# A change to a kernel

A Trainium2 kernel in raw Bass. Each change is traced through the code before it is run; then its result is given, and at the end why.

## The inputs

From the reference program:

~~~python
D_MODEL = 1024
BATCH = 1
SEQ = 512
DEPTH = 2
GRID_W = 64
WIN_ROWS = 8
WIN_COLS = 16
NA_HEADS = 16
NA_HEAD_DIM = D_MODEL // NA_HEADS
DIFF_HEADS = 8
DIFF_HEAD_DIM = D_MODEL // (2 * DIFF_HEADS)
Q_BLOCK = 128
N_BUCKETS = 32
MAX_DISTANCE = 128
N_GROUPS = 4
EXPERTS_PER_GROUP = 4
N_EXPERTS = N_GROUPS * EXPERTS_PER_GROUP
TOP_K_INNER = 2
D_EXPERT = 512
MOE_BLOCK = 256
N_MIXERS = 2
N_NA_LAYERS = (DEPTH + 1) // 2
N_DIFF_LAYERS = DEPTH // 2
RMS_EPS = 1e-6
kernel_name = 'hybrid_natten_diffattn_hmoe_encoder'
_drawn_inputs = setup_inputs
def setup_inputs(seed: int = 0) -> dict:
    key = jax.random.key(seed)
    ks = jax.random.split(key, 26)
    f32 = jnp.float32
    D = D_MODEL
    def nrm(k, shape, scale):
        return jax.random.normal(k, shape, f32) * scale
    return {
        'x': nrm(ks[0], (BATCH, SEQ, D), 1.0),
        'mix_norm_g': 1.0 + nrm(ks[1], (DEPTH, D), 0.02),
        'ffn_norm_g': 1.0 + nrm(ks[2], (DEPTH, D), 0.02),
        'na_w_qkv': nrm(ks[3], (N_NA_LAYERS, D, 3 * D), D ** -0.5),
        'na_w_o': nrm(ks[4], (N_NA_LAYERS, D, D), D ** -0.5),
        'na_q_g': 1.0 + nrm(ks[5], (N_NA_LAYERS, NA_HEAD_DIM), 0.02),
        'na_k_g': 1.0 + nrm(ks[6], (N_NA_LAYERS, NA_HEAD_DIM), 0.02),
        'na_rpb': nrm(ks[7], (N_NA_LAYERS, NA_HEADS, 2 * WIN_ROWS - 1, 2 * WIN_COLS - 1), 0.1),
        'diff_w_qkv': nrm(ks[8], (N_DIFF_LAYERS, D, 3 * D), D ** -0.5),
        'diff_w_o': nrm(ks[9], (N_DIFF_LAYERS, D, D), D ** -0.5),
        'diff_q_g': 1.0 + nrm(ks[10], (N_DIFF_LAYERS, DIFF_HEAD_DIM), 0.02),
        'diff_k_g': 1.0 + nrm(ks[11], (N_DIFF_LAYERS, DIFF_HEAD_DIM), 0.02),
        'diff_lq1': nrm(ks[12], (N_DIFF_LAYERS, DIFF_HEAD_DIM), 0.1),
        'diff_lk1': nrm(ks[13], (N_DIFF_LAYERS, DIFF_HEAD_DIM), 0.1),
        'diff_lq2': nrm(ks[14], (N_DIFF_LAYERS, DIFF_HEAD_DIM), 0.1),
        'diff_lk2': nrm(ks[15], (N_DIFF_LAYERS, DIFF_HEAD_DIM), 0.1),
        'diff_subln_g': 1.0 + nrm(ks[16], (N_DIFF_LAYERS, 2 * DIFF_HEAD_DIM), 0.02),
        'rel_bias': nrm(ks[17], (N_BUCKETS, DIFF_HEADS), 0.1),
        'router_group_w': nrm(ks[18], (DEPTH, D, N_GROUPS), D ** -0.5),
        'router_group_b': nrm(ks[19], (DEPTH, N_GROUPS), 0.01),
        'router_expert_w': nrm(ks[20], (DEPTH, D, N_EXPERTS), D ** -0.5),
        'router_expert_b': nrm(ks[21], (DEPTH, N_EXPERTS), 0.01),
        'moe_w_gate': nrm(ks[22], (DEPTH, N_EXPERTS, D, D_EXPERT), D ** -0.5),
        'moe_w_up': nrm(ks[23], (DEPTH, N_EXPERTS, D, D_EXPERT), D ** -0.5),
        'moe_w_down': nrm(ks[24], (DEPTH, N_EXPERTS, D_EXPERT, D), D_EXPERT ** -0.5),
    }
def setup_inputs(seed=0):
    import zlib
    import numpy as np
    out = dict(_drawn_inputs(seed))
    spreads = {}
    factors = {'na_k_g': 2.792,
     'diff_k_g': 2.886,
     'diff_lq2': 5.484,
     'diff_subln_g': 2.852,
     'router_group_b': 2.847}
    for name, (base, spread) in spreads.items():
        noise = np.random.default_rng([zlib.crc32(name.encode()), seed]).standard_normal(out[name].shape)
        drawn = base * np.exp(spread * noise) if base else spread * noise
        out[name] = __import__('jax').numpy.asarray(drawn.astype(out[name].dtype))
    for name, factor in factors.items():
        out[name] = (out[name] * factor).astype(out[name].dtype)
    return out
~~~

## The kernel

This version passes the check below. Parts that the changes do not touch are left out, as marked.

~~~python
import math
from collections import namedtuple
from contextlib import ExitStack, contextmanager
import numpy as np
import concourse.bass as bass
from concourse import mybir
ALU = mybir.AluOpType
ACT = mybir.ActivationFunctionType
F32 = mybir.dt.float32
F32R = mybir.dt.float32r
I32 = mybir.dt.int32
AX_X = mybir.AxisListType.X
P = 128
D = 1024
SEQ = 512
TT = SEQ // P
KD = D // P
CH = 512
GRID_W = 64
ROWS = SEQ // GRID_W
WIN_ROWS, WIN_COLS = 8, 16
# ... lines 22 to 24 left out
DIFF_HEADS = 8
N_BUCKETS, MAX_DISTANCE = 32, 128
# ... lines 27 to 32 left out
N_PARAM = 16
# ... lines 34 to 63 left out
def constants():
# ... lines 65 to 77 left out
    for n, (q0, k0) in enumerate([(0, 0), (GRID_W - TILE_COLS, GRID_W - 2 * TILE_COLS)]):
# ... lines 79 to 81 left out
        seen = (k[None, :] >= start[:, None]) & (k[None, :] < start[:, None] + WIN_COLS)
        part("mask")[:, 256 * n:256 * (n + 1)] = np.where(seen, 0, FAR)[::-1]
# ... lines 84 to 87 left out
class Seen:
    def __init__(self):
        self.n, self.extra = {}, {}
    def now(self, name):
        n = self.n.get(name, 0)
        return n + self.extra[name] if name in self.extra else n
    def next(self, name):
        n = self.now(name)
# ... lines 96 to 98 left out
    def turns(self, i, times, per):
        start = dict(self.n)
        self.extra = {k: i * v for k, v in per.items()}
        yield
        self.extra = {}
        for k in set(start) | set(self.n) | set(per):
            had = self.n.get(k, 0) - start.get(k, 0)
            assert had == per.get(k, 0), (k, had, per.get(k, 0))
            self.n[k] = start.get(k, 0) + per.get(k, 0) * times
Further = namedtuple("Further", "slots hits rows rows_read xg xT_full xT w w_used up silu hid hT_full hT "
                     "y_full y y_written y_got step one")
def build(nc, x_in, mix_g, ffn_g, na_qkv, na_o, na_qg, na_kg, na_rpb, df_qkv, df_o, df_qg, df_kg,
          lq1, lk1, lq2, lk2, subln_g, rel_bias, rg_w, rg_b, re_w, re_b, w_gate, w_up, w_down,
          const_in, bucket_in, out):
    with ExitStack() as ctx:
        def sb(name, shape, dt=F32):
            return ctx.enter_context(nc.sbuf_tensor(name, shape, dt))
# ... lines 116 to 125 left out
        def sem(name):
            return ctx.enter_context(nc.semaphore(name))
# ... lines 128 to 130 left out
        dist_bias = scratch("dist_bias", [DIFF_HEADS, 2 * SEQ])
# ... lines 132 to 135 left out
        wring = sb_with_twin("wring", [P, 3, KD * CH])
        qkv = sb_with_twin("qkv", [P, TT, 3 * D])
        hT = sb_with_twin("hT", [P, KD, SEQ])
# ... lines 139 to 147 left out
        wr = sb("wr", [P, KD, 20])
# ... lines 149 to 195 left out
        ident, before, ones, iota, mask = (view(n) for n in ("ident", "before", "ones", "iota", "mask"))
# ... lines 197 to 207 left out
        sq = work[:, 0:1024].rearrange("p (u n) -> p u n", u=2)
        xg = work[:, 0:1024]
        xT = work[:, 1024:2048].rearrange("p (k n) -> p k n", k=KD)
        xT_low = qkT[:].rearrange("p a n -> p (a n)").rearrange("p (k n) -> p k n", k=KD)
# ... lines 212 to 216 left out
        flat = qkv[:].rearrange("p t n -> p (t n)")
        y_got = flat[:, 0:8 * D].rearrange("p (t a n) -> p t a n", t=TT, a=2)
        w_up_hi = flat[:, 0:2 * KD * CH].rearrange("p (s n) -> p s n", s=2)
        w_over = flat[:, 0:3 * KD * CH].rearrange("p (s n) -> p s n", s=3)
        table = qkv[0:NG, :, D:D + 4 * TAB_R]
        flat_bias = bias[:].rearrange("p a n -> p (a n)")
        bkt = flat_bias[0:N_BUCKETS, 0:2 * SEQ]
        rpb_sb = flat_bias[0:NG, 1024:1024 + 465].rearrange("p (r c) -> p r c", r=2 * WIN_ROWS - 1)
        relb = flat_bias[0:N_BUCKETS, 1504:1504 + DIFF_HEADS]
        lvec = flat_bias[:, 1520:1520 + 4 * HD].rearrange("p (a n) -> p a n", a=4)
        lprod = o_sb[:, 0:2, 0:HD]
        dist_sb = qkT[0:DIFF_HEADS].rearrange("p a n -> p (a n)")
        psum = ctx.enter_context(nc.psum_tensor("psum", [P, 8, CH], F32))
        def bank(b, w=CH):
            return psum[:, b, 0:w]
        const_loaded, param_loaded = sem("const_loaded"), sem("param_loaded")
        x_loaded = [sem(f"x_loaded_{t}") for t in range(TT)]
        x_in_order, gain_loaded, router_loaded = sem("x_in_order"), sem("gain_loaded"), sem("router_loaded")
        squared, rstd_ready, h_ready = sem("squared"), sem("rstd_ready"), sem("h_ready")
        lam_sums, lam_exps, gains_scaled = sem("lam_sums"), sem("lam_exps"), sem("gains_scaled")
# ... lines 237 to 242 stand in the diff
        chunk_done = [sem(f"chunk_done_{s}") for s in range(3)]
        bank_full = [sem(f"bank_full_{b}") for b in range(8)]
        bank_read = [sem(f"bank_read_{b}") for b in range(8)]
        sq_ready, sq_read, norms_ready = sem("sq_ready"), sem("sq_read"), sem("norms_ready")
        qkv_ready = sem("qkv_ready")
        stage_ready = sem("stage_ready")
        q_full, k_full, oT_full = sem("q_full"), sem("k_full"), sem("oT_full")
        qT_ready, kT_ready, oT_ready = sem("qT_ready"), sem("kT_ready"), sem("oT_ready")
        scores_full, scores_taken = sem("scores_full"), sem("scores_taken")
        pT_full = [sem(f"pT_full_{n}") for n in range(2)]
        pT_taken = [sem(f"pT_taken_{n}") for n in range(2)]
        v_full, v_taken = sem("v_full"), sem("v_taken")
        v_staged, probs_ready = sem("v_staged"), sem("probs_ready")
        bias_loaded = [sem(f"bias_loaded_{n}") for n in range(4)]
        bias_masked, max_ready = sem("bias_masked"), sem("max_ready")
# ... lines 258 to 273 left out
        def qkv_use(layer, s, i):
            return per_layer[s] * layer + 1 + i
# ... lines 276 to 285 left out
        def w_cols(s):
            return wring[:, s, :].rearrange("p (k n) -> p k n", k=KD)
        w_hi = work[:, 1024:5120].rearrange("p (b n) -> p b n", b=2)
        h_tiles = h[:].rearrange("p t (k n) -> p t k n", k=KD)
        def half_chunk(s, b):
            return wring[:, s, b * 2048:(b + 1) * 2048]
        def chunk_of(layer, c):
            return (c % 3, qkv_use(layer, c % 3, c // 3)) if c < 6 else (c - 6, out_use(layer, c - 6))
        def w_rows(s):
            return wring[:, s, :].rearrange("p (k n) -> p k n", k=KF)
        qkv_w, out_w = [na_qkv[0], df_qkv[0]], [na_o[0], df_o[0]]
# ... lines 297 to 301 left out
        def _(sp):
            def load(s, use, src, k):
                if not (isinstance(use, int) and use == 1):
                    sp.wait_ge(chunk_done[s], use - 1)
                for b in range(2):
                    dst = wring[:, s, b * 2048:(b + 1) * 2048].rearrange("p (k n) -> p k n", k=k // 2)
                    sp.dma_start(dst, src[:, b * (k // 2):(b + 1) * (k // 2), :]).then_inc(w_loaded[s][b], 16)
            def cols(w, c):
                return w.rearrange("(k p) n -> p k n", p=P)[:, :, c * CH:(c + 1) * CH]
# ... lines 311 to 313 left out
                for n in range(2):
                    head = 2 * j + n
                    if head >= 4:
                        sp.wait_ge(max_ready, head - 3)
                    for masked, a, w, first in ((0, 0, 256, 0), (1, 256, 384, -TILE_COLS), (0, 640, 256, -TILE_COLS)):
                        at = (masked * NG + head) * ROWS * TAB_R + (first + COFF_PAD) * ROWS
                        sp.dma_start(na_bias[head % 4][:, a:a + w],
                                     bass.AP(rpb_table.tensor, at, [[ROWS, TILE_COLS], [TAB_R, ROWS], [1, w]])
                                     ).then_inc(bias_loaded[head % 4], 16)
            def bias_head(j):
                n = j % 2
                sp.wait_ge(max_ready, NG if j < 2 else NG + TT * (j - 1))
                sp.dma_start(bias[:, n, :], bass.AP(dist_bias.tensor, j * 2 * SEQ, [[1, P], [1, BIAS_W]])
                             ).then_inc(bias_loaded[n], 16)
            perm = x_in[0].rearrange("(r c) d -> c r d", c=GRID_W)
# ... lines 329 to 334 stand in the diff
                for b in range(2):
                    sp.dma_start(gcol[b * HD:(b + 1) * HD, n:n + 1],
                                 g[0].rearrange("(d o) -> d o", o=1)).then_inc(param_loaded, 16)
            sp.dma_start(gcol[:, 4:5], subln_g[0].rearrange("(d o) -> d o", o=1)).then_inc(param_loaded, 16)
            for n, v in enumerate((lq1, lk1, lq2, lk2)):
                sp.dma_start(lvec[:, n, :], v.to_broadcast([P, HD])).then_inc(param_loaded, 16)
            sp.dma_start(rpb_sb, na_rpb[0]).then_inc(param_loaded, 16)
            for layer in range(2):
                for i in range(2):
# ... lines 344 to 350 stand in the diff
                if layer == 0:
                    sp.wait_ge(table_written, 48)
                    bias_pair(0)
                for s in range(2):
                    load(s, out_use(layer, s), cols(out_w[layer], s), KD)
                if layer == 0:
                    sp.wait_ge(chunk_done[2], qkv_use(0, 2, 1))
                    for j in range(1, PAIRS):
                        bias_pair(j)
                else:
                    for j in range(DIFF_HEADS):
                        bias_head(j)
                def load_up(e):
                    load(0, expert_use(layer, 0, e), expert(w_gate[layer], e), KD)
                    load(1, expert_use(layer, 1, e), expert(w_up[layer], e), KD)
                def load_down(e):
                    load(2, expert_use(layer, 2, e), expert(w_down[layer], e), KF)
# ... lines 368 to 370 left out
                with sp.Fori(0, NE - 2) as i:
# ... lines 372 to 374 left out
                with sp.If(fullest(sp, layer) > P):
                    with sp.Fori(0, NE) as e:
                        sp.wait_ge(mo[layer].w_used, e + 1)
                        for n, (w, k) in enumerate(((w_gate, KD), (w_up, KD), (w_down, KF))):
# ... lines 379 to 385 left out
        def _(pool):
            seen = Seen()
            def link(ins):
                ins.then_inc(pool_step, 1)
                pool.wait_ge(pool_step, seen.next(pool_step) + 1)
# ... lines 391 to 395 left out
            def stage_heads(j, steps_before):
                if not (isinstance(j, int) and j + steps_before == 0):
                    pool.wait_ge(kT_ready, j + steps_before)
                for s in range(2):
                    pool.tensor_tensor(
                        stage[:, s].rearrange("p t (g d) -> p t g d", g=2),
                        qkv[:, :, bass.ds(j * P + s * D, P)].rearrange("p t (g d) -> p t g d", g=2),
                        rqk[:, :, s, bass.ds(2 * j, 2)].unsqueeze(3).to_broadcast([P, TT, 2, HD]),
                        ALU.mult).then_inc(stage_ready, 1)
            def stage_values(j, m, first=False):
                if not first:
                    pool.wait_ge(oT_full, j - 1)
                pool.tensor_copy(na_v[:, m], qkv[:, :, bass.ds(j * P + 2 * D, P)]).then_inc(v_staged, 1)
# ... lines 409 to 423 left out
            pool.wait_ge(param_loaded, 16 * N_PARAM)
# ... lines 425 to 434 left out
            pool.wait_ge(dist_built, 1)
            pool.dma_start(dist_bias, dist_sb).then_inc(table_written, 16)
            pool.wait_ge(const_loaded, 16)
            for layer in range(2):
# ... lines 439 to 442 left out
                if layer == 0:
# ... lines 444 to 449 left out
                    with pool.Fori(0, PAIRS // 2 - 1) as i:
# ... lines 451 to 456 left out
                else:
                    for j in range(3):
                        stage_heads(j, PAIRS)
                    with pool.Fori(0, PAIRS - 3) as i:
# ... lines 461 to 468 left out
                def gather(e):
                    if not isinstance(e, int):
                        pool.wait_ge(xT_ready, e + NE * layer)
                    pool.tensor_copy(tok_one[:], tok_row[:, bass.ds(e, 1)]).then_inc(pool_step, 1)
                    pool.wait_ge(pool_step, seen.next(pool_step) + 1)
                    pool.sem_inc(pool_waited, 1)
# ... lines 475 to 477 left out
                with pool.Fori(0, NE - 1) as i, seen.turns(i, NE - 1, {pool_step: 1}):
                    gather(i + 1)
                with pool.If(fullest(pool, layer) > P):
                    pool.wait_ge(mo[layer].rows, 1)
                    with pool.Fori(0, NE) as e:
                        with pool.Fori(0, MORE) as b:
# ... lines 484 to 488 left out
                            pool.sem_inc(pool_waited, 1)
# ... lines 490 to 510 left out
        def _(act):
            seen = Seen()
            def full(b):
                act.wait_ge(bank_full[b], seen.next(bank_full[b]) + 1)
            def read(b, ins):
                ins.then_inc(bank_read[b], 1)
                seen.next(bank_read[b])
            def both(**times):
                return {k: n for b, n in times.items() for k in (bank_full[int(b[1:])], bank_read[int(b[1:])])}
# ... lines 520 to 526 left out
            def w_high(layer, c, b):
                s, use = chunk_of(layer, c)
                act.wait_ge(w_loaded[s][b], use * 16)
                if c:
# ... lines 531 to 533 left out
                    else:
                        act.wait_ge(chunk_done[last[0]], last[1])
                act.activation(rounded(w_hi[:, b]), half_chunk(s, b), ACT.Copy).then_inc(w_hi_ready, 1)
            def norm_and_turn(n, square_ready, write=False):
                for t in range(TT + 1):
                    if t < TT:
                        act.wait_ge(*square_ready(t))
                        act.activation(h[:, t, :], x[:, t, :], ACT.Square, accum_out=sumsq[:, t:t + 1]).then_inc(squared, 1)
                    for u in {0: (), TT: (TT - 2, TT - 1)}.get(t, (t - 2,) if t > 1 else ()):
                        for b in range(2):
                            at = 2 * (u % 2) + b
                            full(at)
                            dst, src = hT[:, 4 * b:4 * b + 4, u * P:(u + 1) * P], bank(at).rearrange("p (k n) -> p k n", k=4)
                            if write:
                                read(at, act.activation(dst, src, ACT.Copy))
                            else:
                                act.activation(rounded(dst), src, ACT.Copy).then_inc(hT_hi_ready, 1)
                                seen.next(bank_read[at])
# ... lines 552 to 555 left out
            def copy_qT(layer, j, m):
                act.wait_ge(q_full, j + (PAIRS * layer + 1))
                act.activation(qk_of[layer][m][:, 0, :].rearrange("p (t n) -> p t n", t=TT), tiles_reversed(0), ACT.Copy,
                               scale=gcol[:, 2 * layer:2 * layer + 1]).then_inc(qT_ready, 1)
            def copy_pT(dst, n, count):
                act.wait_ge(pT_full[n], count)
                act.activation(dst, bank((1, 6)[n], dst.shape[-1]), ACT.Copy).then_inc(pT_taken[n], 1)
            def copy_oT(layer, j):
                act.wait_ge(oT_full, j + (PAIRS * layer + 1))
                dst = oT[:, bass.ds(j, 1), :].rearrange("p o n -> p (o n)")
                if layer == 0:
                    act.activation(dst.rearrange("p (r t c) -> p t c r", r=ROWS, t=TT),
                                   tiles_reversed(7).rearrange("p t (c r) -> p t c r", r=ROWS), ACT.Copy
                                   ).then_inc(oT_ready, 1)
                else:
                    act.activation(dst.rearrange("p (t n) -> p t n", t=TT), tiles_reversed(0), ACT.Copy,
# ... lines 572 to 574 left out
            for layer in range(2):
                norm_and_turn(2 * layer, (lambda t: (x_loaded[t], 16)) if layer == 0 else (lambda t: (x_done, t + 1)))
                act.wait_ge(h_ready, TT * (2 * layer + 1))
                load_gain(ffn_g[layer])
                if layer == 0:
                    w_high(0, 0, 0)
                    w_high(0, 0, 1)
                    act.wait_ge(param_loaded, 16 * N_PARAM)
                    for n, f in ((0, HD ** -0.5), (2, HD ** -0.5), (4, 1.0 - LAMBDA_INIT)):
                        act.activation(gcol[:, n:n + 1], gcol[:, n:n + 1], ACT.Copy, scale=f).then_inc(gains_scaled, 1)
                    act.wait_ge(lam_sums, 2)
                    act.activation(lam[:, 2:4], lam[:, 0:2], ACT.Exp).then_inc(lam_exps, 1)
                    act.wait_ge(gains_scaled, 3)
                for c in range(6):
                    if c < 5:
                        w_high(layer, c + 1, 0)
# ... lines 591 to 604 stand in the diff
                act.sem_inc(qkv_ready, 1)
                if layer == 0:
                    def copies(j, n, back=False):
                        for t in (0, 2):
                            act.wait_ge(pT_full[0], j * 4 + (2 * n + t // 2 + 1))
                            dst = p_turned(n, t)
                            act.activation(dst, bank(1, dst.shape[1] * P).rearrange("p (k n) -> p k n", n=P), ACT.Copy
                                           ).then_inc(pT_taken[0], 1)
                    def step(j, m, first=False, second=False, last=False):
                        for n in range(2):
                            if n == 0:
                                if not last:
                                    copy_qT(0, j + 1, 1 - m)
                                if not first:
                                    copies(j - 1, 1)
# ... lines 620 to 631 left out
                    with act.Fori(0, PAIRS // 2 - 2) as i:
# ... lines 633 to 638 left out
                else:
                    def copy_tile(j, t):
                        copy_pT(df_pT[:, t % 2, :], t % 2, j * 2 + (4 * PAIRS + t // 2 + 1))
                    def step(j, m, first=False, second=False, last=False):
                        for t in range(TT):
                            if t >= 2:
                                copy_tile(j, t - 2)
                            elif not first:
# ... lines 647 to 659 left out
                    with act.Fori(0, PAIRS // 2 - 2) as i:
# ... lines 661 to 669 left out
                for t in range(TT):
                    act.activation(rounded(h_tiles[:, t]), oT[:, :, t * P:(t + 1) * P], ACT.Copy
# ... lines 672 to 686 left out
                def silu_of(e):
                    act.wait_ge(chunk_done[0], expert_use(layer, 0, e))
                    act.activation(silu, bank(0), ACT.Silu).then_inc(silu_ready, 1)
                def results(e):
                    act.wait_ge(y_written, e * 16 + (NE * 16 * layer + 16))
                    full(2)
                    read(2, act.activation(y_sb[:, 0:CH], bank(2), ACT.Copy))
                    act.wait_ge(chunk_done[2], expert_use(layer, 2, e))
                    read(3, act.activation(y_sb[:, CH:D], bank(3), ACT.Copy))
                    act.wait_ge(bank_read[3], seen.now(bank_read[3]))
                    act.dma_start(y_rows[bass.ds(e * P, P)], y_sb).then_inc(y_written, 16)
                def copy_hidT():
                    full(1)
                    read(1, act.activation(hidT.rearrange("p k n -> p (k n)"), bank(1), ACT.Copy))
                def up_high(s, e):
                    for b in range(2):
                        act.wait_ge(w_loaded[s][b], (e + (per_layer[s] * (layer + 1) - NE + 1)) * 16)
                        act.activation(rounded(w_up_hi[:, s, b * 2048:(b + 1) * 2048]), half_chunk(s, b), ACT.Copy
                                       ).then_inc(up_hi_ready, 1)
                def xT_high(e):
                    for b in range(2):
                        act.wait_ge(x_turned, e * 2 + (2 * NE * layer + b + 1))
                        act.activation(rounded(xT[:, 4 * b:4 * b + 4, :].rearrange("p k n -> p (k n)")), bank(4 + b),
                                       ACT.Copy).then_inc(xT_hi_ready, 1)
# ... lines 711 to 719 left out
                if layer == 0:
                    act.sem_inc(y_written, 16)
# ... lines 722 to 725 left out
                per = both(b1=1, b2=1) | {bank_read[3]: 1}
                with act.Fori(0, NE - 2) as i, seen.turns(i, NE - 2, per):
# ... lines 728 to 730 left out
                with act.If(fullest(act, layer) > P):
                    act.sem_inc(mo[layer].y_written, 16)
                    with act.Fori(0, NE) as e:
                        with act.Fori(0, MORE) as b:
# ... lines 735 to 738 left out
                            act.activation(hidT.rearrange("p k n -> p (k n)"), bank(2), ACT.Copy
                                           ).then_inc(mo[layer].hT, 1)
                            act.wait_ge(mo[layer].y_full, q + 1)
                            act.activation(y_sb[:, 0:CH], bank(3), ACT.Copy)
                            act.activation(y_sb[:, CH:D], bank(7), ACT.Copy).then_inc(mo[layer].y, 1)
# ... lines 744 to 751 left out
        def _(dve):
            seen = Seen()
            def link(ins, step=dve_step):
                ins.then_inc(step, 1)
                dve.wait_ge(step, seen.next(step) + 1)
            def full(b, alone=False):
                dve.wait_ge(bank_full[b], seen.next(bank_full[b]) + 1)
                if alone:
                    dve.sem_inc(dve_waited, 1)
            def read(b, ins):
                ins.then_inc(bank_read[b], 1)
                seen.next(bank_read[b])
# ... lines 764 to 768 left out
            def hT_low(layer, t):
                for b in range(2):
                    at = 2 * (t % 2) + b
                    dve.wait_ge(hT_hi_ready, 8 * layer + 2 * t + b + 1)
                    dve.tensor_tensor(rounded(h_tiles[:, t, 4 * b:4 * b + 4]), bank(at).rearrange("p (k n) -> p k n", k=4),
                                      read_rounded(hT[:, 4 * b:4 * b + 4, t * P:(t + 1) * P]), ALU.subtract).then_inc(bank_read[at], 1)
# ... lines 775 to 780 left out
            def copy_kT(layer, j, m):
                dve.wait_ge(k_full, j + (PAIRS * layer + 1))
                dve.tensor_scalar(qk_of[layer][m][:, 1, :], bank(0), gcol[:, 2 * layer + 1:2 * layer + 2], None,
                                  ALU.mult).then_inc(kT_ready, 1)
            def bc(v, n):
                return v.unsqueeze(2).to_broadcast([P, v.shape[1], n])
            dve.sem_inc(sq_read, 2)
            for t in range(TT):
                norm(0, t)
                if t > 1:
                    hT_low(0, t - 2)
            hT_low(0, 2)
            hT_low(0, 3)
            w_low(0, 0, 0)
            w_low(0, 0, 1)
            dve.wait_ge(param_loaded, 16 * N_PARAM)
# ... lines 797 to 807 stand in the diff
            for layer in range(2):
                for c in range(6):
                    if c < 5:
                        w_low(layer, c + 1, 0)
                    for t in range(TT if c < 4 else 0):
                        dve.wait_ge(sq_ready, 16 * layer + 4 * c + t + 1)
                        dve.tensor_reduce(ss[:, t].rearrange("p s g -> p (s g)")[:, 8 * c:8 * c + 8],
                                          sq[:, t % 2, :].rearrange("p (g d) -> p g d", g=8), AX_X, ALU.add
# ... lines 816 to 821 stand in the diff
                        dve.tensor_scalar(flat_ss, flat_ss, 1.0 / HD, EPS, ALU.mult, ALU.add).then_inc(norms_ready, 1)
                if layer == 0:
                    def scores(j, m, n, first):
                        for t in range(TT):
                            a, z = SCORE_AT[t], SCORE_AT[t + 1]
                            if t == 0:
                                dve.wait_ge(bias_masked, j * 2 + (n + 1))
                                if not first:
                                    dve.wait_ge(pT_full[1], j * 4 + (2 * n - 2))
                            dve.wait_ge(scores_full, j * 8 + (4 * n + t + 1))
                            dve.sem_inc(dve_waited, 1)
                            dve.tensor_tensor_reduce(
                                na_s[:, n, a:z], bank(2 + t, z - a), na_bias[2 * m + n][:, BIAS_AT[t]:BIAS_AT[t] + z - a],
                                1.0, LOWEST, ALU.add, ALU.max, top[:, n, t:t + 1]).then_inc(scores_taken, 1)
                        dve.wait_ge(scores_taken, j * 8 + (4 * n + 4))
                        dve.tensor_scalar(ntop[:, n, :], top[:, n, :], -1.0, None, ALU.mult).then_inc(max_ready, 1)
# ... lines 838 to 863 left out
                    with dve.Fori(0, PAIRS // 2 - 2) as i, seen.turns(i, PAIRS // 2 - 2, {dve_step: 4}):
# ... lines 865 to 869 left out
                else:
# ... lines 871 to 879 left out
                    def scores(j, m, t):
                        for c in range(2):
                            dve.wait_ge(scores_full, j * 8 + (8 * PAIRS + 2 * t + c + 1))
                            dve.sem_inc(dve_waited, 1)
# ... lines 884 to 904 left out
                    def step(j, m, first=False, second=False, last=False):
                        dve.wait_ge(bias_loaded[m], (j - m) * 8 + (48 * PAIRS // 2 + 16))
                        for t in range(TT):
# ... lines 908 to 914 left out
                            elif not first:
# ... lines 916 to 923 left out
                    with dve.Fori(0, PAIRS // 2 - 2) as i, seen.turns(i, PAIRS // 2 - 2, {dve_step: 18}):
# ... lines 925 to 943 left out
                for n in range(2):
                    if n:
                        w_low(layer, 7, 1)
                    for t in range(TT):
                        xs = x[:, t, n * CH:(n + 1) * CH]
                        if t < TT - 1:
                            full(4 + t)
                        else:
                            dve.wait_ge(chunk_done[n], out_use(layer, n))
                        if n == 0:
                            read(4 + t, dve.tensor_tensor(xs, bank(4 + t), xs, ALU.add))
# ... lines 955 to 966 left out
                full(4)
# ... lines 968 to 981 left out
                full(5)
                rank = bank(5, 64).rearrange("p (t e) -> p t e", t=TT)
                link(dve.tensor_reduce(n_max, psum[:, 5, 64:80], AX_X, ALU.max))
# ... lines 985 to 992 left out
                full(6)
# ... lines 994 to 1014 left out
                def xT_lower(e):
                    for b in range(2):
                        dve.wait_ge(xT_hi_ready, e * 2 + (2 * NE * layer + b + 1))
                        ins = dve.tensor_tensor(rounded(xT_low[:, 4 * b:4 * b + 4, :].rearrange("p k n -> p (k n)")),
# ... lines 1019 to 1021 left out
                def hidden(e):
                    dve.wait_ge(silu_ready, e + (NE * layer + 1))
                    dve.wait_ge(chunk_done[1], expert_use(layer, 1, e))
# ... lines 1025 to 1033 left out
                with dve.Fori(0, NE - 1) as i:
                    next_expert(i + 1, lambda: hidden(i))
                hidden(NE - 1)
                with dve.If(fullest(dve, layer) > P):
# ... lines 1038 to 1055 left out
                    with dve.Fori(0, NE) as e:
                        with dve.Fori(0, MORE) as b:
# ... lines 1058 to 1082 left out
        def _(pe):
            seen = Seen()
            def wait_read(b):
                n = seen.now(bank_read[b])
                if not (isinstance(n, int) and n == 0):
                    pe.wait_ge(bank_read[b], n)
            def fill(b, counted=True):
                wait_read(b)
                if counted:
                    seen.next(bank_read[b])
            def loaded(s, b, use):
                pe.wait_ge(w_loaded[s][b], use * 16)
            def transpose_h(n, t):
                pe.wait_ge(h_ready, TT * n + t + 1)
                for b in range(2):
                    to = 2 * (t % 2) + b
                    fill(to)
                    for k in range(4):
                        at = (4 * b + k) * P
                        ins = pe.transpose(psum[:, to, k * P:(k + 1) * P], h[:, t, at:at + P], ident)
# ... lines 1103 to 1110 stand in the diff
                    pe.wait_ge(oT_split, TT * layer + t + 1)
                low = half_chunk(s, b).rearrange("p (k n) -> p k n", k=4)
                high = w_hi[:, b].rearrange("p (k n) -> p k n", k=4)
                for k in range(4):
                    turned, lying = hT[:, 4 * b + k, t * P:(t + 1) * P], h_tiles[:, t, 4 * b + k]
                    hi, lo = (lying, turned) if out_proj else (turned, lying)
                    for n, (l, r) in enumerate(((hi, high), (hi, low), (lo, high))):
                        ins = pe.matmul(bank(b0 + t), rounded(l), rounded(r[:, k, :]),
                                        start=b == 0 and k == 0 and n == 0, stop=b == 1 and k == 3 and n == 2)
# ... lines 1120 to 1126 stand in the diff
                        project_half(layer, c, s, b, t, b0)
            def route(layer, t):
                if t == 0:
                    pe.wait_ge(router_loaded, 64 * (layer + 1))
                    fill(4, counted=False)
                wait_read(2 * (t % 2) + 1)
                for k in range(KD):
                    ins = pe.matmul(psum[:, 4, t * 20:(t + 1) * 20], hT[:, k, t * P:(t + 1) * P], wr[:, k, :],
                                    start=k == 0, stop=k == KD - 1)
                if t == TT - 1:
                    ins.then_inc(bank_full[4], 1)
            def four_tiles(b, src):
                for t in range(TT):
                    ins = pe.transpose(psum[:, b, t * P:(t + 1) * P], src[:, t, :], ident)
                return ins
            def transpose_q(layer, j):
                pe.wait_ge(stage_ready, j * 2 + (2 * PAIRS * layer + 1))
                four_tiles(0, stage[:, 0]).then_inc(q_full, 1)
            def transpose_k(layer, j):
                pe.wait_ge(stage_ready, j * 2 + (2 * PAIRS * layer + 2))
                pe.wait_ge(qT_ready, j + (PAIRS * layer + 1))
                four_tiles(0, stage[:, 1]).then_inc(k_full, 1)
            def transpose_o():
# ... lines 1150 to 1170 stand in the diff
                            pe.wait_ge(kT_ready, j + 1)
                        at = n * HD
                        qk = qk_of[0][m]
                        for t in tiles:
                            k0, k1 = KEY_TILES[t]
                            if not first:
                                pe.wait_ge(scores_taken, j * 8 + (4 * n + t - 3))
                            pe.matmul(bank(2 + t, (k1 - k0) * P), qk[at:at + HD, 0, t * P:(t + 1) * P],
                                      qk[at:at + HD, 1, k0 * P:k1 * P], start=True, stop=True
                                      ).then_inc(scores_full, 1)
                    def transpose_p(j, n, tiles, first=False):
                        for t in tiles:
                            k0, k1 = KEY_TILES[t]
                            pe.wait_ge(probs_ready, j * 8 + (4 * n + t + 1))
                            if not (first and t < 2):
                                pe.wait_ge(pT_taken[t % 2], j * 4 + (2 * n + t // 2))
                            for k in range(k1 - k0):
                                a = SCORE_AT[t] + k * P
                                ins = pe.transpose(psum[:, (1, 6)[t % 2], k * P:(k + 1) * P], na_s[:, n, a:a + P], ident)
                            ins.then_inc(pT_full[t % 2], 1)
                    def times_v(j, m, n, first=False):
# ... lines 1192 to 1197 left out
                        for k, (t0, t1) in enumerate(KEY_TILES):
                            opened = [t for t in range(t0, t1) if KEY_TILES[t][0] == k]
                            for tiles in ([t for t in range(t0, t1) if t not in opened], opened):
                                if tiles:
                                    at = SCORE_AT[k] + (tiles[0] - t0) * P
                                    w = len(tiles) * P
                                    ins = pe.matmul(psum[n * HD:(n + 1) * HD, 7, tiles[0] * P:tiles[0] * P + w],
# ... lines 1205 to 1233 left out
                    with pe.Fori(0, PAIRS // 2 - 2) as i:
# ... lines 1235 to 1240 left out
                else:
# ... lines 1242 to 1250 left out
                    def transpose_p(j, t):
                        pe.wait_ge(mixed, j * TT + (t + 1))
                        pe.wait_ge(pT_taken[t % 2], j * 2 + (4 * PAIRS + t // 2))
                        for k in range(TT):
                            ins = pe.transpose(psum[:, (1, 6)[t % 2], k * P:(k + 1) * P],
                                               df_s[:, t, 0, k * P:(k + 1) * P], ident)
                        ins.then_inc(pT_full[t % 2], 1)
                    def times_v(j, t):
                        if t == 0 and not (isinstance(j, int) and j == 0):
                            pe.wait_ge(v_taken, j)
                        pe.wait_ge(pT_taken[t % 2], j * 2 + (4 * PAIRS + t // 2 + 1))
                        for k in range(TT):
                            ins = pe.matmul(psum[:, 7, t * P:(t + 1) * P], df_pT[:, t % 2, k * P:(k + 1) * P],
                                            qkv[:, k, bass.ds(j * P + 2 * D, P)], start=k == 0, stop=k == TT - 1)
                        if t == TT - 1:
                            ins.then_inc(v_full, 1)
                    def step(j, m, first=False, second=False, last=False):
                        for t in range(TT):
# ... lines 1269 to 1274 left out
                            elif not last:
# ... lines 1276 to 1278 left out
                            elif not first:
# ... lines 1280 to 1282 left out
                            elif not first:
# ... lines 1284 to 1298 left out
                    with pe.Fori(0, PAIRS // 2 - 2) as i:
# ... lines 1300 to 1314 left out
                project(layer, 6, 0, 4)
                for t in range(TT):
                    project_half(layer, 7, 1, 0, t, 4, counted=False)
                for t in range(3):
                    project_half(layer, 7, 1, 1, t, 4)
                transpose_h(2 * layer + 1, 0)
                project_half(layer, 7, 1, 1, 3, 4)
# ... lines 1322 to 1330 left out
                fill(5, counted=False)
                for t in range(TT):
                    for u in range(t + 1):
                        pe.matmul(psum[:, 5, t * NE:(t + 1) * NE], before if u == t else ones, chosen[:, u, :],
                                  start=u == 0, stop=u == t)
                for u in range(TT):
                    ins = pe.matmul(psum[:, 5, TT * NE:(TT + 1) * NE], ones, chosen[:, u, :], start=u == 0, stop=u == TT - 1)
                ins.then_inc(bank_full[5], 1)
                pe.wait_ge(hits_ready, 2 * layer + 2)
                fill(6, counted=False)
# ... lines 1341 to 1344 left out
                ins.then_inc(bank_full[6], 1)
                def transpose_x(e):
                    pe.wait_ge(xg_loaded, e * 16 + (NE * 16 * layer + 16))
                    for b in range(2):
                        for k in range(4):
                            at = (b * 4 + k) * P
                            ins = pe.transpose(psum[:, 4 + b, k * P:(k + 1) * P], xg[:, at:at + P], ident)
                        ins.then_inc(x_turned, 1)
                def up(s, b, e):
                    fill(b, counted=False)
                    high = w_up_hi[:, s].rearrange("p (k n) -> p k n", k=KD)
                    for k in range(KD):
                        if k % 4 == 0:
                            pe.wait_ge(up_split, e * 4 + (4 * NE * layer + 2 * s + k // 4 + 1))
                        for n, (l, r) in enumerate(((xT, high), (xT, w_cols(s)), (xT_low, high))):
                            ins = pe.matmul(bank(b), rounded(l[:, k, :]), rounded(r[:, k, :]),
                                            start=k == 0 and n == 0, stop=k == KD - 1 and n == 2)
                    ins.then_inc(chunk_done[s], 1)
                def transpose_hid(e):
                    pe.wait_ge(hid_ready, e + (NE * layer + 1))
                    fill(1)
                    for k in range(KF):
                        ins = pe.transpose(psum[:, 1, k * P:(k + 1) * P], hid[:, k * P:(k + 1) * P], ident)
                    ins.then_inc(bank_full[1], 1)
                def down(e):
                    wait_read(1)
                    use = expert_use(layer, 2, e)
                    for n in range(2):
                        fill(2 + n)
                        for k in range(KF):
                            if n == 0 and k % 2 == 0:
                                loaded(2, k // 2, use)
                            ins = pe.matmul(bank(2 + n), hidT[:, k, :], w_rows(2)[:, k, n * CH:(n + 1) * CH],
                                            start=k == 0, stop=k == KF - 1)
                        ins.then_inc(chunk_done[2] if n else bank_full[2], 1)
# ... lines 1380 to 1391 left out
                per = {bank_read[1]: 1, bank_read[2]: 1, bank_read[3]: 1}
                with pe.Fori(0, NE - 2) as i, seen.turns(i, NE - 2, per):
# ... lines 1394 to 1396 left out
                with pe.If(fullest(pe, layer) > P):
                    further = mo[layer]
                    pe.sem_inc(further.w_used, 1)
                    for b in range(MORE):
                        pe.wait_ge(further.hits, 2 * b + 2)
                        for a in range(2):
                            for t in range(TT):
                                ins = pe.matmul(psum[:, 6, b * NE:(b + 1) * NE], hits[a][:, t, :], tok_hot[a][:, t, :],
                                                start=a == 0 and t == 0, stop=a == 1 and t == TT - 1)
                        ins.then_inc(further.rows_read, 1)
                    with pe.Fori(0, NE) as e:
                        with pe.Fori(0, MORE) as b:
                            q = e * MORE + b
                            pe.wait_ge(further.xg, q * 16 + 16)
                            for k in range(KD):
                                ins = pe.transpose(psum[:, 4 + k // 4, k % 4 * P:(k % 4 + 1) * P],
# ... lines 1413 to 1416 left out
                            for n in range(2):
                                for k in range(KD):
                                    ins = pe.matmul(bank(n), xT[:, k, :], w_over[:, n, k * CH:(k + 1) * CH],
                                                    start=k == 0, stop=k == KD - 1)
                            ins.then_inc(further.up, 1)
                            pe.wait_ge(further.hid, q + 1)
                            for k in range(KF):
                                ins = pe.transpose(psum[:, 2, k * P:(k + 1) * P], hid[:, k * P:(k + 1) * P], ident)
                            ins.then_inc(further.hT_full, 1)
                            pe.wait_ge(further.hT, q + 1)
                            for n in range(2):
                                for k in range(KF):
                                    at = k * D + n * CH
                                    ins = pe.matmul(bank(7 if n else 3), hidT[:, k, :], w_over[:, 2, at:at + CH],
# ... lines 1431 to 1433 left out
                        pe.sem_inc(further.w_used, 1)
# ... lines 1435 to 1449 left out
~~~

## The check

Each version is built for the chip and then run in the instruction-level simulator with its race detector on. The run must end, and the outputs must be finite and agree with the reference within bounds. A version can fail by a data race, a semaphore race, a deadlock, NaN or inf, wrong values, a read of memory that it has not written, or a refusal by the build. The simulator fills memory that was never written with NaN and refuses most reads of bytes that still belong to an earlier tile. The race detector takes semaphore waits and drains, with what follows from them, as order. Queue order serves between TensorE's matmuls and transposes, except in the row-tile case below; on another engine it does not order a compute instruction's write after an earlier compute instruction's read, whatever the distance. It also counts as data races, when nothing orders them, two engines on one PSUM bank and 32-partition quadrant, reads included; two matmuls from different row tiles of one tiling mode into one bank and quadrant; and two Pool instructions in which different Q7 cores both read or both write the same 16 partitions, the cores being counted from each operand's start partition. A wait on an engine's compute instruction covers its earlier compute instructions. Most reads of SBUF or PSUM bytes last written under another tensor's name are refused, padding included.

## Change 1, to the kernel above

~~~diff
--- before.py
+++ after.py
@@ -237,6 +237,7 @@
         dist_built, table_written = sem("dist_built"), sem("table_written")
         w_loaded = [[sem(f"w_loaded_{s}{b}") for b in range(2)] for s in range(3)]
         w_hi_ready, w_split, half_done = sem("w_hi_ready"), sem("w_split"), sem("half_done")
+        first_full, first_read = sem("first_full"), sem("first_read")
         up_hi_ready, up_split = sem("up_hi_ready"), sem("up_split")
         x_turned, xT_hi_ready = sem("x_turned"), sem("xT_hi_ready")
         hT_hi_ready, oT_hi_ready, oT_split = sem("hT_hi_ready"), sem("oT_hi_ready"), sem("oT_split")
@@ -329,6 +330,7 @@
             for t in range(TT):
                 sp.dma_start(x[:, t, :], perm[t * TILE_COLS:(t + 1) * TILE_COLS]).then_inc(x_loaded[t], 16)
             sp.dma_start(cst[:], const_in).then_inc(const_loaded, 16)
+            load(0, 1, cols(qkv_w[0], 0), KD)
             sp.dma_start(bkt, bucket_in).then_inc(param_loaded, 16)
             sp.dma_start(relb, rel_bias).then_inc(param_loaded, 16)
             for n, g in enumerate((na_qg, na_kg, df_qg, df_kg)):
@@ -344,7 +346,8 @@
                     for s in range(3):
                         if layer and i == 0 and s == 1:
                             sp.wait_ge(y_loaded[TT - 1], 32)
-                        load(s, qkv_use(layer, s, i), cols(qkv_w[layer], 3 * i + s), KD)
+                        if (layer, i, s) != (0, 0, 0):
+                            load(s, qkv_use(layer, s, i), cols(qkv_w[layer], 3 * i + s), KD)
                     if layer == 0 and i == 0:
                         sp.wait_ge(h_ready, TT)
                         sp.dma_start(x[:], x_in[0].rearrange("(t p) d -> p t d", p=P)).then_inc(x_in_order, 16)
@@ -591,14 +594,21 @@
                     if layer == 0 and c == 2:
                         act.wait_ge(table_written, 48)
                     for t in range(TT):
-                        if t < TT - 1:
-                            full(t)
+                        b = t if c else TT + t
+                        if t == TT - 1:
+                            act.wait_ge(chunk_done[c % 3], qkv_use(layer, c % 3, c // 3))
+                        elif c:
+                            full(b)
                         else:
-                            act.wait_ge(chunk_done[c % 3], qkv_use(layer, c % 3, c // 3))
+                            act.wait_ge(first_full, 3 * layer + t + 1)
                         if c < 4:
                             act.wait_ge(sq_read, 16 * layer + 4 * c + t + 1)
-                            act.activation(sq[:, t % 2, :], bank(t), ACT.Square).then_inc(sq_ready, 1)
-                        read(t, act.activation(qkv[:, t, c * CH:(c + 1) * CH], bank(t), ACT.Copy))
+                            act.activation(sq[:, t % 2, :], bank(b), ACT.Square).then_inc(sq_ready, 1)
+                        copy = act.activation(qkv[:, t, c * CH:(c + 1) * CH], bank(b), ACT.Copy)
+                        if c:
+                            read(b, copy)
+                        else:
+                            copy.then_inc(first_read, 1)
                     if c < 5:
                         w_high(layer, c + 1, 1)
                 act.wait_ge(bank_read[3], seen.now(bank_read[3]))
@@ -797,11 +807,6 @@
             for n in range(2):
                 dve.tensor_tensor_reduce(lprod[:, n], lvec[:, 2 * n], lvec[:, 2 * n + 1], 1.0, 0.0, ALU.mult, ALU.add,
                                          lam[:, n:n + 1]).then_inc(lam_sums, 1)
-            for n in range(2):
-                full(4 + n)
-                read(4 + n, dve.tensor_copy(dist_sb[:, n * CH:(n + 1) * CH], psum[0:DIFF_HEADS, 4 + n, :]))
-            dve.wait_ge(bank_read[5], seen.now(bank_read[5]))
-            dve.sem_inc(dist_built, 1)
             dve.wait_ge(lam_exps, 1)
             link(dve.tensor_tensor(negl, lam[:, 3:4], lam[:, 2:3], ALU.subtract))
             link(dve.tensor_scalar(negl, negl, -LAMBDA_INIT, None, ALU.add))
@@ -816,6 +821,12 @@
                                           ).then_inc(sq_read, 1)
                     if c < 5:
                         w_low(layer, c + 1, 1)
+                    if layer == 0 and c == 1:
+                        for n in range(2):
+                            full(4 + n)
+                            read(4 + n, dve.tensor_copy(dist_sb[:, n * CH:(n + 1) * CH], psum[0:DIFF_HEADS, 4 + n, :]))
+                        dve.wait_ge(bank_read[5], seen.now(bank_read[5]))
+                        dve.sem_inc(dist_built, 1)
                     if c == 3:
                         dve.wait_ge(sq_read, 2 + 16 * (layer + 1))
                         flat_ss = ss[:].rearrange("p t s g -> p (t s g)")
@@ -1103,8 +1114,9 @@
                     ins.then_inc(bank_full[to], 1)
             def project_half(layer, c, s, b, t, b0, counted=True):
                 out_proj = isinstance(c, int) and c >= 6
+                first = isinstance(c, int) and c == 0
                 if b == 0:
-                    fill(b0 + t, counted=counted)
+                    fill(b0 + t, counted=counted and not first)
                 if t == 0:
                     pe.wait_ge(w_split, c * 2 + (16 * layer + b + 1))
                 if out_proj and b == 0:
@@ -1120,7 +1132,7 @@
                 if b == 0 and t == TT - 1:
                     ins.then_inc(half_done, 1)
                 if b == 1:
-                    ins.then_inc(chunk_done[s] if t == TT - 1 else bank_full[b0 + t], 1)
+                    ins.then_inc(chunk_done[s] if t == TT - 1 else first_full if first else bank_full[b0 + t], 1)
             def project(layer, c, s, b0):
                 for b in range(2):
                     for t in range(TT):
@@ -1150,21 +1162,28 @@
                 four_tiles(0, o_sb).then_inc(oT_full, 1)
             pe.wait_ge(const_loaded, 16)
             for layer in range(2):
+                transpose_h(2 * layer, 0)
+                transpose_h(2 * layer, 1)
                 for t in range(TT):
-                    transpose_h(2 * layer, t)
-                if layer == 0:
-                    pe.wait_ge(param_loaded, 16 * N_PARAM)
-                    for n in range(2):
-                        fill(4 + n)
-                        pe.matmul(psum[0:DIFF_HEADS, 4 + n, :], relb, bkt[:, n * CH:(n + 1) * CH], start=True,
-                                  stop=True).then_inc(bank_full[4 + n], 1)
+                    for b in range(2):
+                        wait_read(2 * (t % 2) + b)
+                    project_half(layer, 0, 0, 0, t, TT)
+                    if t + 2 < TT:
+                        transpose_h(2 * layer, t + 2)
+                for t in range(TT):
+                    project_half(layer, 0, 0, 1, t, TT)
+                for c in range(1, 6):
+                    project(layer, c, c % 3, 0)
+                    if layer == 0 and c == 1:
+                        pe.wait_ge(param_loaded, 16 * N_PARAM)
+                        for n in range(2):
+                            pe.wait_ge(first_read, n + 1)
+                            fill(4 + n)
+                            pe.matmul(psum[0:DIFF_HEADS, 4 + n, :], relb, bkt[:, n * CH:(n + 1) * CH], start=True,
+                                      stop=True).then_inc(bank_full[4 + n], 1)
                 for b in range(8):
                     wait_read(b)
-                with pe.Fori(0, 2) as i, seen.turns(i, 2, {bank_read[b]: 3 for b in range(4)}):
-                    for s in range(3):
-                        project(layer, i * 3 + s, s, 0)
-                for b in range(8):
-                    wait_read(b)
+                pe.wait_ge(first_read, TT * (layer + 1))
                 if layer == 0:
                     def scores(j, m, n, tiles, first=False):
                         if n == 0 and 0 in tiles:
~~~

### Trace

1. The hunks, in order.
   - Semaphores: adds `first_full` and `first_read`.
   - SP, start: `load(0, 1, cols(qkv_w[0], 0), KD)` moves ahead of the parameter loads. It touches `wring` slot 0 and `w_loaded[0][0..1]`.
   - SP, layer loop: skips the load for `(0, 0, 0)`.
   - ACT: chunk 0 is evacuated from banks 4 to 7, with `first_full`/`first_read` replacing `bank_full`/`bank_read`. The other chunks keep banks 0 to 3.
   - DVE: the copies of banks 4 and 5 into `dist_sb`, with `dist_built`, move from before the layer loop to the end of chunk 1 of layer 0.
   - PE `project_half`: chunk 0 is not counted in `bank_read` and signals `first_full`.
   - PE, layer loop: chunk 0's first half is interleaved with `transpose_h`, the `relb` matmuls move to after chunk 1, and the `Fori` becomes an unrolled loop, with a final wait on `first_read`.

2. SP loads. The early `load` has `use == 1`, so the `chunk_done` wait is skipped, and each half increments `w_loaded[0][b]` by 16. The later loop leaves out exactly that one use through `if (layer, i, s) != (0, 0, 0)`. Total increments are unchanged, and nothing uses slot 0 earlier in the printed lines. This closes.

3. New semaphore counts. In chunk 0 PE increments `first_full` for t=0, 1, 2, and t=3 goes to `chunk_done[0]`. ACT waits `3 * layer + t + 1`, which is 1, 2, 3 in layer 0 and 4, 5, 6 in layer 1. `first_read` rises 4 per layer, and PE waits `TT * (layer + 1)`, which is 4 and 8. The counts agree.

4. Bank accounting. Each of banks 0 to 3 is filled twice per `transpose_h` series and read twice by `hT_low`, so `bank_read` stands at 2 when chunk 1 arrives. For chunk 0, `fill(b0 + t, counted=counted and not first)` only waits on banks 4 to 7, and no count is added. In layer 0 that count is 0, so there is no wait. ACT adds nothing to `bank_read` for chunk 0 either. Consistent.

5. The new PE start, layer 0, by hand:
   - `transpose_h(0, 0)` waits `h_ready >= 1`, writes banks 0 and 1, and increments their `bank_full` to 1.
   - `transpose_h(0, 1)` waits `h_ready >= 2` and writes banks 2 and 3.
   - t=0: `wait_read(0)` and `wait_read(1)` wait for 1 each, which `hT_low(0, 0)` gives.
   - `project_half(0, 0, 0, 0, 0, 4)`: with `t == 0` it runs `pe.wait_ge(w_split, c * 2 + (16 * layer + b + 1))`, that is `w_split >= 1`.
   - Only after that does `transpose_h(2 * layer, t + 2)`, for tile 2, come.

   Question: can `w_split` reach 1 before tiles 2 and 3 are transposed?

6. The DVE side. The printed order is `norm(0, t)` for t=0..3 with `hT_low(0, t - 2)` for t=2 and 3, so `hT_low(0, 0)` and `hT_low(0, 1)` run inside the loop. Then come `hT_low(0, 2)`, `hT_low(0, 3)`, `w_low(0, 0, 0)`, `w_low(0, 0, 1)`. The body of `w_low` is left out. Sixteen `w_split` counts per layer, two per chunk for eight chunks, match one per `w_low`, and `hT_low` as printed increments only `bank_read[at]`. So the first `w_split` comes after `hT_low(0, 2)` on DVE. That call begins with `dve.wait_ge(hT_hi_ready, 8 * layer + 2 * t + b + 1)`, which is 5 for t=2, b=0.

7. The ACT side of that 5. `norm_and_turn(0, ...)` increments `hT_hi_ready` twice per tile: 1 and 2 for u=0, 3 and 4 for u=1. For u=2 it first runs `full(at)` with at=0, which waits `bank_full[0] >= 2`: the local count is 1 already. The second increment of `bank_full[0]` comes in `transpose_h(0, 2)` on PE. Chunk 0 cannot supply it, since its outputs go to banks 4 to 7 and signal `first_full`.

8. The chain closes into a cycle:
   - PE is held at `w_split >= 1` before `transpose_h(0, 2)`.
   - DVE is held in `hT_low(0, 2)` at `hT_hi_ready >= 5` before `w_low(0, 0, 0)`.
   - ACT is held at `bank_full[0] >= 2` until `transpose_h(0, 2)`.

   A second path closes the same way: `w_high(0, 0, 0)` on ACT, which raises `w_hi_ready`, is called after `norm_and_turn` has returned, so the rounded high half that `project_half` reads from `w_hi` is not made until all four tiles have been turned. Each engine has its own instruction stream and is held at its wait; the Trainium skill says that cross-engine order comes only through semaphores. TensorE's reorder window pulls only LDWEIGHTS ahead, so it does not carry the later transposes past the wait.

9. Could anything break the cycle? The diff alters no DVE line between `hT_low(0, 1)` and `w_low`, and on ACT nothing before the chunk loop. Moving the weight DMA earlier affects only `w_loaded`, on which nobody in the cycle waits. In the previous code PE issued all four transposes before any `w_split` wait, so the same DVE and ACT order was satisfiable there. Here it is not, on any schedule.

10. Remaining places, briefly. The `relb` matmuls wait `first_read >= 1` and `>= 2` before reusing banks 4 and 5, so chunk 0's readers are ordered. DVE's `full(4 + n)` follows `w_low(0, 2, 1)`, whose ACT half comes after chunk 1's evacuation and does not need the distance table. ACT's `table_written >= 48` at c=2 needs `dist_built`, which DVE gives after c=1. PE issues the `relb` matmuls before chunk 2, so no further cycle shows there. The operands are the same kinds as before: ACT reads PSUM, and DVE writes SBUF.

11. Any fault met before the stall? Up to it PE has written banks 0 to 3 under `h_ready` and read order, and SP has written `wring` slot 0 and other loads to other bytes, but for `x`, which it loads again behind its wait for `h_ready`. No race or unwritten read appears on the printed lines. The forecast is a deadlock at the start of layer 0: PE at `w_split >= 1`, DVE at `hT_hi_ready >= 5`, ACT at `bank_full[0] >= 2`. It is certain on every schedule and precedes the end of chunk 0.

Verdict before the run: it deadlocks (chance of passing: 3 in 100).

### Result

The version deadlocked.

~~~text
DeadlockException: Deadlock detected!
simulate(): machine quiescent with 45 timeline(s) still parked — deadlock:
  core 0 I-2112: parked on SemWait { wait: SyncWait { sync_type: semaphore, id: 132, ant_name: Some("hT_hi_ready"), wait_mode: sem_ge_imm, wait_value: Some(5), wait_reg: None }, receive_overhead_ns: 7 }
  core 0 I-3789: parked on SemWait { wait: SyncWait { sync_type: semaphore, id: 124, ant_name: Some("w_split"), wait_mode: sem_ge_imm, wait_value: Some(1), wait_reg: None }, receive_overhead_ns: 29 }
[cut]
~~~

## Trying a fix

Step 8 found this cycle. I-2112 is DVE's wait for `hT_hi_ready` 5, and I-3789 is PE's wait for `w_split` 1. The interleaving sets it off by holding `transpose_h(2 * layer, t + 2)` behind that wait; PE must issue all four transposes first.

~~~diff
--- before.py
+++ after.py
@@ -1163,12 +1163,10 @@
             pe.wait_ge(const_loaded, 16)
             for layer in range(2):
-                transpose_h(2 * layer, 0)
-                transpose_h(2 * layer, 1)
+                for t in range(TT):
+                    transpose_h(2 * layer, t)
                 for t in range(TT):
                     for b in range(2):
                         wait_read(2 * (t % 2) + b)
                     project_half(layer, 0, 0, 0, t, TT)
-                    if t + 2 < TT:
-                        transpose_h(2 * layer, t + 2)
                 for t in range(TT):
                     project_half(layer, 0, 0, 1, t, TT)
~~~

With all four transposes ahead of `w_split`, ACT reaches `hT_hi_ready` 8 and DVE reaches `w_low` in both layers. `wait_read` now asks for the second read of each bank, which covers every tile's split. Banks 4 to 7, the early load and the moved distance table stay. The risk is a second fault in that moved table or in a left-out line; the printed counts close, so a pass is likely. Chance of passing: 85 in 100.

The patched version passed the check.

The run confirms that this order ends and its values agree, in the simulator; it was not run on a chip. The patch cures the deadlock but adds order: it gives up the interleaving in both layers, and layer 1's need for that is not shown. "must issue all four transposes first" is too strong: `w_high` and `w_low` could move earlier instead. "`hT_hi_ready` 8" holds for layer 0; layer 1 ends at 16.

## Why change 1 failed

The deciding rule is that a wait may not stand in front of the work that its own producer needs, directly or through another engine. It comes from the code's semaphore waits and from each engine's program order. Before the change, PE issued each layer's four transposes ahead of that layer's first `w_split` wait, so DVE and ACT could finish the turning first. The Trainium skill's page on debugging hangs names an unsatisfiable set of waits as a cause, so a chip would likely hang too (not run).

The trace in hindsight. The forecast was right; steps 5 to 8 decided it.

Step 4 is false in "Each of banks 0 to 3 is filled twice per `transpose_h` series and read twice by `hT_low`, so `bank_read` stands at 2 when chunk 1 arrives". The fills and reads are right, and 2 holds for layer 0; in layer 1 the counts of layer 0 are added.

Step 6 inferred `w_low`'s increment, its body being left out; the parked `w_split` wait supports it. Step 10's claim of no further cycle is supported by the patched version's pass, in the simulator only.

To carry over. When a change puts a wait ahead of an engine's remaining steps, trace that wait back through the producing engines' program order, for each place where the sequence runs, to see whether its producer needs a step now placed behind that wait.
